# A change to a kernel

A Trainium2 kernel in Tile for eight cores. Each change is traced through the code before it is run; then its result is given, and at the end why.

## The inputs

From the reference program:

~~~python
D_MODEL = 1024
BATCH = 1
SEQ = 512
DEPTH = 2
D_MIX = D_MODEL
CHUNK = 128
A_GROUPS = 4
A_WIDTH = D_MIX // 4
A_HEAD = A_WIDTH // A_GROUPS
B_GROUPS = 4
B_WIDTH = D_MIX // 4
CONV_W = 3
C_HEADS = 4
C_WIDTH = D_MIX // 2
C_HEAD = C_WIDTH // C_HEADS
ROPE_BASE = 10000.0
D_PROJ = 2 * A_WIDTH + 3 * B_WIDTH + 4 * C_WIDTH
D_FF = 2816
MACARON = 0.5
EPS = 1e-6
kernel_name = "hybrid_gmlp_shortconv_retention_macaron"
_drawn_inputs = setup_float32
def setup_float32(seed: int = 0) -> dict:
    key = jax.random.key(0)
    ks = jax.random.split(key, 18)
    f32 = jnp.float32
    def w(k, shape, fan_in):
        return jax.random.normal(k, shape, f32) * (fan_in ** -0.5)
    def gain(k, shape):
        return 1.0 + 0.1 * jax.random.normal(k, shape, f32)
    return {
        "x": jax.random.normal(ks[0], (BATCH, SEQ, D_MODEL), f32),
        "ffn1_norm": gain(ks[1], (DEPTH, D_MODEL)),
        "ffn1_w_gate": w(ks[2], (DEPTH, D_MODEL, D_FF), D_MODEL),
        "ffn1_w_up": w(ks[3], (DEPTH, D_MODEL, D_FF), D_MODEL),
        "ffn1_w_down": w(ks[4], (DEPTH, D_FF, D_MODEL), D_FF),
        "mix_norm": gain(ks[5], (DEPTH, D_MODEL)),
        "w_in": w(ks[6], (DEPTH, D_MODEL, D_PROJ), D_MODEL),
        "gmlp_v_norm": gain(ks[7], (DEPTH, A_WIDTH)),
        "gmlp_w_s": w(ks[8], (DEPTH, A_GROUPS, CHUNK, CHUNK), CHUNK),
        "gmlp_b_s": 1.0 + 0.1 * jax.random.normal(ks[9], (DEPTH, A_GROUPS, CHUNK), f32),
        "conv_w": w(ks[10], (DEPTH, CONV_W, B_WIDTH), CONV_W),
        "ret_gn": gain(ks[11], (DEPTH, C_WIDTH)),
        "w_out": w(ks[12], (DEPTH, D_MIX, D_MODEL), D_MIX),
        "ffn2_norm": gain(ks[13], (DEPTH, D_MODEL)),
        "ffn2_w_gate": w(ks[14], (DEPTH, D_MODEL, D_FF), D_MODEL),
        "ffn2_w_up": w(ks[15], (DEPTH, D_MODEL, D_FF), D_MODEL),
        "ffn2_w_down": w(ks[16], (DEPTH, D_FF, D_MODEL), D_FF),
        "final_norm": gain(ks[17], (D_MODEL,)),
    }
def setup_float32(seed=0):
    import zlib
    import numpy as np
    out = dict(_drawn_inputs(seed))
    spreads = {}
    factors = {}
    for name, (base, spread) in spreads.items():
        noise = np.random.default_rng([zlib.crc32(name.encode()), seed]).standard_normal(out[name].shape)
        drawn = base * np.exp(spread * noise) if base else spread * noise
        out[name] = __import__('jax').numpy.asarray(drawn.astype(out[name].dtype))
    for name, factor in factors.items():
        out[name] = (out[name] * factor).astype(out[name].dtype)
    return out
def setup_inputs():
    return {k: jnp.asarray(v).astype(jnp.bfloat16) for k, v in setup_float32(0).items()}
~~~

## The kernel

This version passes the check below. Parts that the changes do not touch are left out, as marked.

~~~python
import contextlib
import math
import ml_dtypes
import numpy as np
import concourse.bass as bass
from concourse import mybir
BF = mybir.dt.bfloat16
F32 = mybir.dt.float32
ALU = mybir.AluOpType
ACT = mybir.ActivationFunctionType
SYNC = mybir.DependencyInfo(mybir.DependencyClass.Sync, mybir.DependencyReason.DATA)
NCORE = 8
S, D, FF = 512, 1024, 2816
FL = FF // NCORE
DEPTH = 2
NCH = 4
KT = D // 128
EPS = 1e-6
MT = [(0, 128), (128, 128), (256, 96)]
PW = 640
ALL8 = ("core_a", "core_b", "hbm")
def input_shard_spec():
    spec = {}
    for f in ("ffn1", "ffn2"):
        spec[f + "_w_gate"] = (None, None, ALL8)
        spec[f + "_w_up"] = (None, None, ALL8)
        spec[f + "_w_down"] = (None, ALL8, None)
    spec["w_in"] = (None, ALL8, None)
    return spec
def _consts():
    ident = np.eye(128, dtype=np.float64)
# ... lines 32 to 54 left out
    one = np.ones((128, 1))
# ... lines 56 to 58 left out
def _const_a():
    return _consts()[0]
def _const_b():
    return _consts()[1]
def _const_f32():
    ident16 = np.zeros((128, 16))
    ident16[:16] = np.eye(16)
    ones = np.ones((128, 128))
    neghalf = np.full((128, 1), -0.5)
    return np.ascontiguousarray(np.concatenate([ident16, ones, neghalf], axis=1).astype(np.float32))
def _const_core():
    out = np.zeros((NCORE, 128, 132), dtype=np.float64)
# ... lines 71 to 82 left out
LAT = {
    ("PE", "PE"): 0.0, ("PE", "DVE"): 0.2, ("PE", "ACT"): 0.22, ("PE", "POOL"): 0.2, ("PE", "SP"): 0.0, ("SP", "SP"): 0.0,
    ("DVE", "DVE"): 0.13, ("DVE", "ACT"): 0.15, ("DVE", "PE"): 0.25, ("DVE", "POOL"): 0.16,
    ("ACT", "ACT"): 0.13, ("ACT", "DVE"): 0.15, ("ACT", "PE"): 0.25, ("ACT", "POOL"): 0.16,
    ("POOL", "POOL"): 0.12, ("POOL", "DVE"): 0.1, ("POOL", "ACT"): 0.1, ("POOL", "PE"): 0.2, ("POOL", "DMA"): 0.5,
    ("DMA", "PE"): 0.47, ("DMA", "DVE"): 0.35, ("DMA", "ACT"): 0.35, ("DMA", "POOL"): 0.35, ("DMA", "SP"): 0.3,
    ("ACT", "ACT"): 0.13, ("SP", "DMA"): 1.5, ("ACT", "DMA"): 1.5,
    ("LP", "SP"): 0.95, ("LP", "PE"): 4.0, ("LP", "DVE"): 4.0, ("LP", "ACT"): 4.0, ("LP", "POOL"): 4.0,
    ("LD", "SP"): 0.95, ("LD", "PE"): 0.95, ("LD", "DVE"): 0.9, ("LD", "ACT"): 0.9, ("LD", "POOL"): 0.9,
}
eng_map = {k: k for k in ("PE", "ACT", "DVE", "POOL", "SP", "DMA")}
MAIN_AT = (
    (-7.7, -17.4, -1.2, -1.2),
    (-3.2, 4.7, 13.3, 16.5),
    (30.3, 32.0, 25.1, 38.2),
    (38.4, 41.4, 51.6, 52.4),
    (42.9, 55.2, 63.4, 65.4),
    (70.7, 72.5, 71.6, 69.3),
)
RAW = (0, 1, 2, 4, 5)
SPLIT = (0, 1, 2, 3)
def main_rank(stage):
    if stage[0] == "init":
        return 100.0 - stage[1]
    if stage[0] != "main":
        return -MAIN_AT[0][stage[1]]
    if stage[3:] and stage[1] == len(MAIN_AT) - 1:
        return -MAIN_AT[-1][0]
    return -MAIN_AT[stage[1]][stage[2]]
class Bank:
    def __init__(self, cls, shape, dtype):
        self.cls, self.shape, self.dtype = cls, shape, dtype
        self.left, self.t, self.idx, self.end, self.used = 0, None, None, 0.0, {}
class Node:
    __slots__ = ("eng", "dur", "deps", "fn", "banks", "chain", "tmin", "succ", "lp", "score", "end", "start",
                 "pending", "stage", "idx", "kind", "ctx")
class Sched:
    def __init__(self):
        self.nodes = []
        self.ctx = ("init", 0)
    def add(self, eng, dur, deps, fn=None, banks=(), chain=True, tmin=0.0, stage=None, kind=None):
        n = Node()
        n.kind = kind or eng
        n.ctx = self.ctx
        n.eng, n.dur, n.fn, n.banks, n.chain, n.tmin, n.stage = eng, dur, fn, banks, chain, tmin, stage
        n.deps = [d for d in deps if d is not None]
        n.succ, n.end, n.start, n.idx = [], None, None, len(self.nodes)
        for d in n.deps:
            d.succ.append(n)
        for b in banks:
            b.left += 1
        self.nodes.append(n)
        return n
    def run(self, classes, alloc):
        order = sorted(self.nodes, key=lambda n: n.idx)
        indeg = {n: len(n.deps) for n in order}
        topo = [n for n in order if not indeg[n]]
        for n in topo:
# ... lines 141 to 232 left out
        return max(n.end for n in order)
def kernel(tc, ins, outs):
    nc = tc.nc
    G = [list(range(NCORE))]
# ... lines 237 to 239 left out
    PE, ACTE, DVE, POOL, SP, DMA = "PE", "ACT", "DVE", "POOL", "SP", "DMA"
    NBLK = 3 * DEPTH
# ... lines 242 to 245 left out
    with contextlib.ExitStack() as es:
# ... lines 247 to 252 left out
        CLASSES = {"mm": 3, "dn": 2, "sm": 3}
        pools = {(c, i): es.enter_context(tc.psum_pool(name=f"p{c}{i}", bufs=1))
                 for c, k in CLASSES.items() for i in range(k)}
        def alloc(b):
            return pools[b.cls, b.idx].tile(b.shape, b.dtype, name=f"{b.cls}{b.idx}", tag="t")
        EN = mybir.EngineType
# ... lines 259 to 261 left out
        add = sc.add
        ca = cst.tile([128, ca_np.shape[1]], BF, name="ca")
        cb = cst.tile([128, cb_np.shape[1]], BF, name="cb")
        neghalf_t = cst.tile([128, 1], F32, name="neghalf")
        cc = cst.tile([128, 132], F32, name="cc")
        ident = ca[:, 0:128]
        sel1 = ca[:, 128:144]
        selh = ca[:, 144:160]
        ones_b = ca[:, 160:161]
# ... lines 271 to 273 left out
        neghalf = neghalf_t[:]
# ... lines 275 to 278 left out
        xs = [cst.tile([128, D], BF, name="xs0")]
        xown = cst.tile([64, D], BF, name="xown")
        gT = cst.tile([128, 7, KT], BF, name="gT")
        gTf = cst.tile([128, KT], F32, name="gTf")
        g8 = cst.tile([8, 7, 128], BF, name="g8")
        win = [wts.tile([128, KT, PW], BF, name=f"win{l}") for l in range(DEPTH)]
        wout = [wts.tile([128, D], BF, name=f"wout{l}") for l in range(DEPTH)]
        wsn = [cst.tile([128, 128], BF, name=f"wsn{l}") for l in range(DEPTH)]
        wsT = [cst.tile([128, 128], BF, name=f"wsT{l}") for l in range(DEPTH)]
        bsc = [cst.tile([128, 1], BF, name=f"bsc{l}") for l in range(DEPTH)]
        bsh = [cst.tile([128, 1], F32, name=f"bsh{l}") for l in range(DEPTH)]
        vgB = [cst.tile([128, 32], BF, name=f"vgB{l}") for l in range(DEPTH)]
        cwB = [cst.tile([128, 3, 32], BF, name=f"cwB{l}") for l in range(DEPTH)]
        gnc = [cst.tile([128, 1], BF, name=f"gnc{l}") for l in range(DEPTH)]
        gnf = [cst.tile([128, 1], F32, name=f"gnf{l}") for l in range(DEPTH)]
        recv = [xch.tile([128, D], BF, name=f"recv{n}") for n in range(NCH)]
        xTg = [xch.tile([128, NCORE, KT, 16], BF, name=f"xTg{n}") for n in range(NCH)]
        xT0 = [xch.tile([128, KT, 128], BF, name="xT00")]
        rsg = [[xch.tile([128, 1], F32, name=f"rsg{i}_{n}") for n in range(NCH)] for i in range(2)]
        last_mm = [None]
        all_loads, last_sp = [], []
        def load(o_, i_, kb, deps=(), tmin=0.0, paced=False, eng=SP):
            def fn():
                d = (nc.sync if eng == SP else nc.scalar).dma_start(out=o_() if callable(o_) else o_, in_=i_)
                if paced and last_mm[0] is not None:
                    tc.add_manual_dep(d.ins, last_mm[0].ins.name, SYNC, reason="pace")
            s = add(eng, 0.4 if eng == SP else 0.1, list(deps) + all_loads[-8:-7] + (last_sp[-1:] if eng == SP else []), fn,
                    tmin=tmin)
            if eng == SP:
                last_sp.append(s)
            all_loads.append(add(DMA, kb / 331.0, [s], kind="LP" if paced else "LD"))
            return all_loads[-1]
        ld = {}
        W = {}
        def ffn_loads(l, f, after=None, tmin=0.0, gap=0.0, mid=None):
            key = (l, f)
            def get(i):
                def g():
                    if key not in W:
                        W[key] = (
                            wff.tile([128, KT, 2, FL], BF, name="wgu"),
                            wff.tile([128, 3, D], BF, name="wd"),
                        )
                    return W[key][i]
                return g
# ... lines 324 to 326 left out
            def one(o_, i_, kb):
                out.append(load(o_, i_, kb, after or (), t[0], paced))
                t[0] += gap
# ... lines 330 to 342 left out
        wz = cst.tile([128, 512], BF, name="wz")
        wz_n = add(DVE, 0.2, [], lambda: nc.vector.memset(wz[:], 0.0))
        bW = Bank("mm", [128, 512], F32)
        def f_warm():
            for _ in range(7):
                nc.tensor.matmul(bW.t[:], wz[:, 0:128], wz[:], start=True, stop=True)
        add(PE, 3.0, [wz_n], f_warm, [bW])
        warm = cst.tile([128, 1], F32, name="warm")
# ... lines 351 to 355 left out
        GI = [2, 4, 1, 3, 5, 6]
        wraw = [None] * DEPTH
        wst = [None] * DEPTH
        def mix_win_load(l, deps=(), tmin=0.0, paced=False):
            def get():
                if wraw[l] is None:
                    wraw[l] = wts.tile([128, 3328], BF, name="wraw")
                return wraw[l]
            out = []
            for c0, c1 in ((1280, 2816), (0, 1280), (2816, 3328)):
                late = paced or (l == 0 and c0 != 1280)
                out.append(load((lambda c0=c0, c1=c1: get()[:, c0:c1]), ins["w_in"][l, :, c0:c1], (c1 - c0) * 0.256,
                                deps, tmin if late else 0.0, late))
                tmin += (c1 - c0) / 1000.0
            ld["win", l] = out
        def mix_small_loads(l, tmin=0.0, paced=False):
            out = []
            def one(o_, i_, kb):
                out.append(load(o_, i_, kb, (), tmin, paced))
# ... lines 375 to 384 left out
        sem_i = [0]
        def exchange(out_ap, in_ap, **kw):
            s_ = coll[0].sems[sem_i[0]]
            sem_i[0] += 1
            inc = coll[0].remote_dma_broadcast_einops(out_ap, in_ap, remote_sem=s_, **kw)
            coll[0].wait_inc(s_, inc, acquire=[out_ap])
        def add_exchange(deps, fn, kb=262):
            tr = add(POOL, 0.12, deps, fn)
            return add(DMA, 0.73 * kb / 262, [tr])
        def mix_win_stage(l, eng):
            def parts():
                r, t = wraw[l], wst[l]
                if t is None:
                    t = wst[l] = wts.tile([128, NCORE, PW], BF, name="wst")
# ... lines 399 to 422 left out
            for i, sz in enumerate(sizes):
                ne = nc.vector if eng == DVE else nc.gpsimd
                dur = 0.07 + sz / 3840.0 if eng == DVE else 0.06 + sz / 1000.0
                def fn(i=i, ne=ne):
                    o_, i_, _ = parts()[i]
                    ne.tensor_copy(o_, i_)
# ... lines 429 to 433 left out
        def mix_small_prep(l):
            bk = Bank("sm", [128, 128], BF)
            tmp = cst.tile([128, 128], BF, name=f"wstmp{l}")
# ... lines 437 to 449 left out
        def tile(nm, shape, dt, n):
            return act.tile(shape, dt, name=f"{nm}{n}")
        sc.ctx = ("init", 60)
        sc.ctx = ("init", 0)
        def gains(i0, i1, deps):
            bk = Bank("mm", [128, i1 - i0, KT], BF)
            def tr():
                for i in range(i0, i1):
                    nc.tensor.transpose(bk.t[:, i - i0, :], g8[:, i, :], ident[0:8, 0:8])
            p_ = add(PE, 0.06 * (i1 - i0), deps + [ld["ca"]], tr, [bk])
            return add(DVE, 0.1, [p_], lambda: nc.vector.tensor_copy(gT[:, i0:i1, :], bk.t[:]), [bk])
# ... lines 461 to 465 left out
        def rs_ap(b, n):
            return rsg[b % 2][n][:] if b or n else rs0[n][:]
        xres = [None] * NCH
        xres_n = {}
        def init_chunk(n):
            sc.ctx = ("init", n)
            T = {}
            def sq():
                T["junk"] = act.tile([128, D], BF, name="junk", tag=f"ob{n}")
                T["ss"] = tile("ss", [128, 1], F32, n)
                nc.scalar.activation(T["junk"][:], xs[n][:], ACT.Square, accum_out=T["ss"][:])
            a = add(ACTE, 1.04, [ld["x", n]], sq)
            def ms():
                T["ms"] = tile("ms", [128, 1], F32, n)
                nc.vector.tensor_scalar(T["ms"][:], T["ss"][:], 1.0 / D, EPS, ALU.mult, ALU.add)
            b = add(DVE, 0.07, [a], ms)
            def rs():
                rs0[n] = tile("rs", [128, 1], F32, n)
                nc.gpsimd.tensor_tensor(rs0[n][:], T["ms"][:], neghalf, ALU.pow)
# ... lines 485 to 489 left out
                def tr(q=q, bk=bk):
                    for k in range(2):
                        o = (2 * q + k) * 128
                        nc.tensor.transpose(bk.t[:, k, :], xs[n][:, o:o + 128], ident)
                e = add(PE, 0.2, [ld["x", n], ld["ca"]], tr, [bk])
                def ev(q=q, bk=bk):
                    if q < 3:
                        nc.vector.tensor_tensor(
                            xT0[n][:, 2 * q:2 * q + 2, :], bk.t[:],
                            gT[:, 0, 2 * q:2 * q + 2].unsqueeze(2).to_broadcast([128, 2, 128]), ALU.mult)
                    else:
                        for k in range(2):
                            nc.scalar.activation(xT0[n][:, 2 * q + k, :], bk.t[:, k, :], ACT.Copy,
                                                 scale=gTf[:, 2 * q + k:2 * q + k + 1])
                evs.append(add(DVE if q < 3 else ACTE, 0.34 if q < 3 else 0.5, [e, gain0_n, gainf_n], ev, [bk]))
            xready[0, n] = evs
        def init_own():
            sc.ctx = ("init", 1)
            T = {}
            bk = Bank("dn", [128, KT, 64], BF)
            def tr(h):
                for k in range(4 * h, 4 * h + 4):
                    nc.tensor.transpose(bk.t[:, k, :], xown[:, k * 128:(k + 1) * 128], ident[0:64, 0:64])
            tr_n = [add(PE, 0.2, ld["xown"] + [ld["ca"]], lambda h=h: tr(h), [bk]) for h in range(2)]
            def sq():
                T["junk"] = act.tile([64, D], BF, name="junk", tag="ob1")
                T["ss"] = act.tile([64, 1], F32, name="ssown")
                nc.scalar.activation(T["junk"][:], xown[:], ACT.Square, accum_out=T["ss"][:])
            a = add(ACTE, 1.04, ld["xown"], sq)
            def ms():
                T["ms"] = act.tile([64, 1], F32, name="msown")
                nc.vector.tensor_scalar(T["ms"][:], T["ss"][:], 1.0 / D, EPS, ALU.mult, ALU.add)
            b_ = add(DVE, 0.07, [a], ms)
            def rs():
                T["rs"] = act.tile([64, 1], F32, name="rsown")
                nc.gpsimd.tensor_tensor(T["rs"][:], T["ms"][:], neghalf[0:64, :], ALU.pow)
            c = add(POOL, 0.51, [b_, nh_n], rs)
            for n in range(NCH):
                sc.ctx = ("init", 1 + n)
                def cp(n=n):
                    xres[n] = xrp.tile([128, 128], F32, name=f"xres{n}")
                    nc.vector.tensor_copy(xres[n][:].rearrange("p (k r) -> p k r", r=16), bk.t[:, :, n * 16:(n + 1) * 16])
                def xg(n=n):
                    T["xg", n] = act.tile([128, KT, 16], BF, name=f"xg{n}", tag=f"xg{n}")
                    xo = T["xg", n][:].rearrange("p k r -> p (k r)").rearrange("p (r k) -> p k r", k=KT)
                    nc.vector.tensor_tensor(xo, bk.t[:, :, n * 16:(n + 1) * 16],
                                            gT[:, 0, :].unsqueeze(2).to_broadcast([128, KT, 16]), ALU.mult)
# ... lines 537 to 543 left out
        def xT_k(b, n, k):
            if b == 0 and n == 0:
                return xT0[n][:, k, :]
            return xTg[n][:].rearrange("p R k r -> p (R k r)").rearrange("p (r k) -> p r k", k=KT)[:, :, k]
        def mm(*a, **k):
            last_mm[0] = nc.tensor.matmul(*a, **k)
        def ffn(b, n, l, f):
            T = {}
# ... lines 552 to 559 left out
            def g_x(k0):
                def fn():
                    w = W[l, f][0]
                    for k in range(k0, k0 + 2):
                        mm(bx.t[:], xT_k(b, n, k), w[:, k, :, 256:352], start=(k == 0), stop=(k == KT - 1))
                return fn
            def g_w(bk, wi, j, k0):
                def fn():
                    w = W[l, f][0]
                    for k in range(k0, k0 + 4):
                        mm(bk.t[:, j, :], w[:, k, wi, j * 128:(j + 1) * 128], xT_k(b, n, k),
                           start=(k == 0 and (j == 0 or not woven)), stop=(k == KT - 1 and (j == 1 or not woven)))
                return fn
            def wblock(bk, wi, prev):
                for j in range(2):
                    for k0 in (0, 4):
                        prev = [add(PE, 0.268, prev + pcs[0:(k0 // 4 + 1) * q_], g_w(bk, wi, j, k0), [bk],
                                    chain=False, stage=stage)]
                return prev
            def xblock(prev):
                for k0 in range(0, KT, 2):
                    prev = [add(PE, 0.2, prev + pcs[0:(k0 // 4 + 1) * q_], g_x(k0), [bx], chain=False, stage=stage)]
                return prev
# ... lines 583 to 598 left out
            def silu_x():
                T["sx"] = tile("sx", [128, 96], BF, n)
                nc.scalar.activation(T["sx"][:], bx.t[:, 0, :], ACT.Silu, scale=rs_ap(b, n) if b in RAW else 1.0)
            sx = add(ACTE, 0.224 if b in RAW else 0.135, px + rready.get((b, n), []), silu_x, [bx])
            def mul_x():
                T["hx"] = tile("hx", [128, 96], BF, n)
                nc.vector.tensor_tensor(T["hx"][:], T["sx"][:], bx.t[:, 1, :], ALU.mult)
# ... lines 606 to 608 left out
            def get_h():
                if "h" not in T:
                    T["h"] = tile("h", [128, 3, 128], BF, n)
                return T["h"]
            h2 = add(ACTE, 0.16, [tx], lambda: nc.scalar.copy(get_h()[0:96, 2, :], bt.t[:]), [bt])
            def silu():
                T["sg"] = tile("sg", [128, 2, 128], BF, n)
                nc.scalar.activation(T["sg"][:], T["gs"][:] if b in RAW else bg.t[:], ACT.Silu)
            if b not in RAW:
                sg = add(ACTE, 0.265, pg, silu, [bg])
            else:
                def f_rb():
                    T["rb"] = tile("rb", [128, 1], BF, n)
                    nc.vector.tensor_copy(T["rb"][:], rs_ap(b, n))
                rb = add(DVE, 0.07, rready[b, n], f_rb)
                bR = Bank("sm", [128, 128], F32)
                rbm = add(PE, 0.14, [rb] + px, lambda: nc.tensor.matmul(
                    bR.t[:], T["rb"][:].to_broadcast([128, 128]), ident, start=True, stop=True), [bR])
                def f_rB():
                    T["rB"] = tile("rB", [128, 128], F32, n)
                    nc.scalar.copy(T["rB"][:], bR.t[:])
                rB = add(ACTE, 0.16, [rbm], f_rB, [bR])
                def f_gs():
                    T["gs"] = tile("gs", [128, 2, 128], F32, n)
                    nc.vector.tensor_tensor(T["gs"][:], bg.t[:], T["rB"][:].unsqueeze(1).to_broadcast([128, 2, 128]),
                                            ALU.mult)
                gs = add(DVE, 0.335, pg + [rB], f_gs, [bg])
                sg = add(ACTE, 0.31, [gs], silu)
            pu = pu0 if woven else wblock(bu, 1, pg)
            hh = add(DVE, 0.335, pu + [sg], lambda: nc.vector.tensor_tensor(
                get_h()[:, 0:2, :], T["sg"][:], bu.t[:], ALU.mult), [bu])
            def lhs(kk):
                mw = MT[kk][1]
                return T["h"][0:mw, kk, :], W[l, f][1][0:mw, kk, :]
            d = ld[l, f]["d"]
            partial_out(b, n, (2, 0, 1), lhs, {2: [h2, d[2]], 0: [hh, d[0]], 1: [hh, d[1]]}, False,
                        (lambda: rs_ap(b, n)) if b in RAW else None, rready.get((b, n), []))
        def partial_out(b, n, ks, lhs, kdeps, whole, scale=None, sdeps=()):
            T = {}
            cps = []
            xs_ = []
            for j in range(2):
                bk = Bank("dn", [128, 512], F32)
                prev = []
                for i, kk in enumerate(ks):
                    def fn(j=j, i=i, kk=kk, bk=bk):
                        a, w = lhs(kk)
                        mm(bk.t[:], a, w[:, j * 512:(j + 1) * 512], start=(i == 0), stop=(i == len(ks) - 1))
                    prev = [add(PE, 0.265, prev + kdeps[kk], fn, [bk])]
                def cp(o, w, e, j=j, bk=bk):
                    def fn():
                        if "ob" not in T:
                            T["ob"] = act.tile([128, D], BF, name=f"ob{n}", tag=f"ob{n}")
                        dst, src = T["ob"][:, j * 512 + o:j * 512 + o + w], bk.t[:, o:o + w]
                        if scale is None:
                            nc.vector.tensor_copy(dst, src) if e == DVE else nc.scalar.copy(dst, src)
                        elif e == DVE:
                            nc.vector.tensor_scalar(dst, src, scale(), None, ALU.mult)
                        else:
                            nc.scalar.activation(dst, src, ACT.Copy, scale=scale())
                    return fn
                prev = prev + list(sdeps)
                e = DVE if j == 0 and not whole else ACTE
                dur = (0.6 if e == DVE else 0.48) if scale is None else (0.66 if e == DVE else 0.57)
                cps.append(add(e, dur, prev, cp(0, 512, e), [bk]))
                if b == NBLK - 1 and n in SPLIT:
                    xs_.append(add_exchange(cps, lambda j=j: exchange(
                        recv[n][:, j * 512:(j + 1) * 512], T["ob"][:, j * 512:(j + 1) * 512],
                        rearrange="R (S a) f -> S (R a) f"), 131))
                    cps = []
            if not xs_:
                xs_.append(add_exchange(cps, lambda: exchange(recv[n][:], T["ob"][:], rearrange="R (S a) f -> S (R a) f")))
            reduce_norm(b, n, xs_)
        carry = {}
        def mixer(b, n, l):
            T = {}
            stage = ("main", b, n)
            b1 = Bank("mm", [128, 256], F32)
            b2 = Bank("mm", [128, 384], F32)
            first = list(xready[b, n]) + ld["winx", l][0:1]
            def group(bk, c0, c1, k0):
                def fn():
                    lh = xTg[n][:].rearrange("p R k r -> p (R k r)").rearrange("p (r k) -> p r k", k=KT)
                    for k in range(k0, k0 + 2):
                        mm(bk.t[:], lh[:, :, k], win[l][:, k, c0:c1], start=(k == 0), stop=(k == KT - 1))
                return fn
            pq = first
            for k0 in range(0, KT, 2):
                pq = [add(PE, 0.265, pq, group(b1, 0, 256, k0), [b1], chain=False, stage=stage)]
            pv = pq + ld["winx", l][1:2]
            for k0 in range(0, KT, 2):
                pv = [add(PE, 0.395, pv, group(b2, 256, 640, k0), [b2], chain=False, stage=stage)]
            raw = b in RAW
            rs_ = rsg[b % 2][n][:] if raw else 1.0
            rr = rready.get((b, n), [])
            ap = 0.09 if raw else 0.0
            def f_qk():
                T["qk"] = tile("qk", [128, 4, 64], BF, n)
                nc.scalar.activation(T["qk"][:], b1.t[:].rearrange("p (a f) -> p a f", f=64), ACT.Copy, scale=rs_)
            qk = add(ACTE, 0.265 + ap, pq + rr, f_qk, [b1])
            def f_t12():
                T["t12"] = tile("t12", [128, 2, 4, 64], BF, n)
                nc.vector.tensor_tensor(T["t12"][:], T["qk"][:].unsqueeze(1).to_broadcast([128, 2, 4, 64]),
                                        csn[:, :, n, :].unsqueeze(2).to_broadcast([128, 2, 4, 64]), ALU.mult)
            t12 = add(DVE, 0.337, [qk, ld["cb"]], f_t12)
            def f_rot():
                T["rot"] = tile("rot", [128, 2, 2, 64], BF, n)
                t1v = T["t12"][:, 0].rearrange("p (q h) f -> p q h f", h=2)
                t2v = T["t12"][:, 1].rearrange("p (q h) f -> p q h f", h=2)
                nc.vector.tensor_tensor(T["rot"][:, :, 0, :], t1v[:, :, 0, :], t2v[:, :, 1, :], ALU.subtract)
                nc.vector.tensor_tensor(T["rot"][:, :, 1, :], t1v[:, :, 1, :], t2v[:, :, 0, :], ALU.add)
            rot = add(DVE, 0.27, [t12], f_rot)
            def f_vb():
                T["vb"] = tile("vb", [128, 128], BF, n)
                nc.scalar.activation(T["vb"][:], b2.t[:, 0:128], ACT.Copy, scale=rs_)
            vb = add(ACTE, 0.16 + ap, pv + rr, f_vb, [b2])
            def f_sg():
                T["sgg"] = tile("sgg", [128, 64], BF, n)
                nc.scalar.activation(T["sgg"][:], b2.t[:, 128:192], ACT.Silu, scale=rs_)
            sgg = add(ACTE, 0.11 + ap, pv + rr, f_sg, [b2])
            def f_ab():
                T["ab"] = tile("ab", [128, 192], BF, n)
                nc.scalar.activation(T["ab"][:], b2.t[:, 192:384], ACT.Copy, scale=rs_)
            ab = add(ACTE, 0.215 + ap, pv + rr, f_ab, [b2])
            def f_x2():
                T["x2"] = tile("x2", [128, 96], BF, n)
                nc.scalar.activation(T["x2"][:], T["ab"][:, 0:96], ACT.Square, scale=math.sqrt(0.044715))
            x2 = add(ACTE, 0.173, [ab], f_x2)
            bT = Bank("sm", [128, 2, 128], BF)
            def f_tr():
                for q in range(2):
                    nc.tensor.transpose(bT.t[:, q, :], T["rot"][:, q, :, :], ident)
            tr = add(PE, 0.14, [rot], f_tr, [bT])
            def f_qkT():
                T["qkT"] = tile("qkT", [128, 2, 128], BF, n)
                nc.scalar.copy(T["qkT"][:], bT.t[:])
# ... lines 745 to 748 left out
            def f_scm():
                T["scm"] = tile("scm", [128, 128], BF, n)
                nc.vector.tensor_tensor(T["scm"][:], bS.t[:], decay, ALU.mult)
# ... lines 752 to 755 left out
                def f_vz():
                    T["vz"] = tile("vz", [128, 128], BF, n)
                    nc.vector.tensor_scalar(T["vz"][:], T["vb"][:], zeta, None, ALU.mult)
# ... lines 759 to 762 left out
                def f_sf():
                    T["sf"] = tile("sf", [128, 128], BF, n)
                    if n == 0:
                        nc.vector.tensor_copy(T["sf"][:], bK.t[:])
                    else:
                        nc.vector.scalar_tensor_tensor(T["sf"][:], prev["T"]["sf"][:], gamc, bK.t[:], ALU.mult, ALU.add)
# ... lines 769 to 771 left out
            def f_pr():
                nc.tensor.matmul(bR.t[:], T["scm"][:], T["vb"][:], start=True, stop=(n == 0))
                if n > 0:
                    nc.tensor.matmul(bR.t[:], T["qkT"][:, 0, :], prev["T"]["sf"][:], start=False, stop=True)
            pr = add(PE, 0.14, [scm, vb] + ([prev["sb"]] if n else []), f_pr, [bR])
            def f_st():
                T["st"] = tile("st", [128, 6], F32, n)
                nc.vector.bn_stats(T["st"][:], bR.t[:])
            def f_mv():
                T["mv"] = tile("mv", [128, 2], F32, n)
                nc.vector.bn_aggr(T["mv"][:], T["st"][:])
            def f_ve():
                T["ve"] = tile("ve", [128, 1], F32, n)
                nc.gpsimd.tensor_tensor(T["ve"][:], T["mv"][:, 1:2], epsc, ALU.add)
            def f_rc():
                T["rc"] = tile("rc", [128, 1], F32, n)
                nc.gpsimd.tensor_tensor(T["rc"][:], T["ve"][:], neghalf, ALU.pow)
            def f_yt():
                T["yt"] = tile("yt", [128, 64], F32, n)
                nc.vector.scalar_tensor_tensor(T["yt"][:], bR.t[:, 0:64], T["mv"][:, 0:1], T["sgg"][:],
                                               ALU.subtract, ALU.mult)
            def get_y():
                if "y" not in T:
                    T["y"] = tile("y", [128, 128], BF, n)
                return T["y"]
            def f_yc():
                nc.vector.tensor_scalar(get_y()[:, 64:128], T["yt"][:], T["rc"][:], None, ALU.mult)
# ... lines 799 to 804 left out
            def f_z():
                T["z"] = tile("z", [128, 32], BF, n)
                nc.gpsimd.tensor_tensor(T["z"][:], T["ab"][:, 128:160], T["ab"][:, 160:192], ALU.mult)
            def f_t4():
                T["t4"] = tile("t4", [128, 96], BF, n)
                nc.vector.scalar_tensor_tensor(T["t4"][:], T["x2"][:], 1.0, T["ab"][:, 0:96], ALU.add, ALU.mult)
            def f_z3():
                T["z3"] = tile("z3", [128, 3, 32], BF, n)
                nc.gpsimd.tensor_tensor(T["z3"][:], T["z"][:].unsqueeze(1).to_broadcast([128, 3, 32]), cwB[l][:], ALU.mult)
            def f_th():
                T["th"] = tile("th", [128, 96], BF, n)
                nc.scalar.activation(T["th"][:], T["t4"][:], ACT.Tanh, scale=math.sqrt(2.0 / math.pi))
            def f_z2():
                T["z2"] = tile("z2", [128, 96], F32, n)
                nc.vector.scalar_tensor_tensor(T["z2"][:], T["th"][:], 1.0, T["ab"][:, 0:96], ALU.add, ALU.mult)
            def f_st2():
                T["st2"] = tile("st2", [128, 6], F32, n)
                nc.vector.bn_stats(T["st2"][:], T["z2"][:, 32:96])
            def f_mv2():
                T["mv2"] = tile("mv2", [128, 2], F32, n)
                nc.vector.bn_aggr(T["mv2"][:], T["st2"][:])
            def f_ve2():
                T["ve2"] = tile("ve2", [128, 1], F32, n)
                nc.gpsimd.tensor_tensor(T["ve2"][:], T["mv2"][:, 1:2], cc[:, 131:132], ALU.add)
            def f_ra():
                T["ra"] = tile("ra", [128, 1], F32, n)
                nc.gpsimd.tensor_tensor(T["ra"][:], T["ve2"][:], neghalf, ALU.pow)
            def f_vn():
                T["vn"] = tile("vn", [128, 32], F32, n)
                nc.vector.scalar_tensor_tensor(T["vn"][:], T["z2"][:, 32:64], T["mv2"][:, 0:1], vgB[l][:],
                                               ALU.subtract, ALU.mult)
            def f_vnb():
                T["vnb"] = tile("vnb", [128, 32], BF, n)
                nc.scalar.activation(T["vnb"][:], T["vn"][:], ACT.Copy, scale=T["ra"][:])
# ... lines 839 to 855 left out
            def f_cv():
                terms = [(shift[i], T["z3"][:, i, :]) for i in range(3)]
                if n > 0:
                    terms += [(halo[i], prev["T"]["z3"][:, i, :]) for i in range(2)]
                for i, (m_, v_) in enumerate(terms):
                    nc.tensor.matmul(bB.t[:], m_, v_, start=(i == 0), stop=(i == len(terms) - 1))
            cv = add(PE, 0.14, [z3, ld["cb"], ld["ca"]] + ([prev["z3"]] if n else []), f_cv, [bB])
            yb = add(DVE, 0.1, [cv, ab], lambda: nc.vector.tensor_tensor(
                get_y()[:, 32:64], bB.t[:], T["ab"][:, 96:128], ALU.mult), [bB])
            carry[b, n] = {"T": T, "z3": z3}
            if kvn:
                carry[b, n]["sf"], carry[b, n]["sb"] = kvn
            bY = Bank("sm", [128, 128], BF)
            yTt = add(PE, 0.07, [ya, yb, yc], lambda: nc.tensor.transpose(bY.t[:], T["y"][:], ident), [bY])
            def f_yT():
                T["yT"] = tile("yT", [128, 128], BF, n)
                nc.scalar.copy(T["yT"][:], bY.t[:])
            yT = add(ACTE, 0.16, [yTt], f_yT, [bY])
            partial_out(b, n, (0,), lambda kk: (T["yT"][:], wout[l][:]), {0: [yT] + ld["prep", l]}, True)
        def reduce_norm(b, n, parts):
            T = {}
            sel = sel1 if b % 3 == 1 else selh
            bA = Bank("sm", [128, 128], F32)
            np_ = KT // len(parts)
            def f_red(j):
                for k in range(j * np_, (j + 1) * np_):
                    nc.tensor.matmul(bA.t[:, k * 16:(k + 1) * 16], recv[n][:, k * 128:(k + 1) * 128], sel,
                                     start=True, stop=True)
            red = [add(PE, 0.185 / len(parts), [p_], (lambda j=j: f_red(j)), [bA]) for j, p_ in enumerate(parts)]
            def f_xr():
                T["xr"] = xrp.tile([128, 128], F32, name=f"xres{n}")
                nc.vector.tensor_tensor(T["xr"][:], bA.t[:], xres[n][:], ALU.add)
                xres[n] = T["xr"]
            xr = add(DVE, 0.2, red + [xres_n[n]], f_xr, [bA])
            xres_n[n] = xr
            def f_sq():
                T["sq"] = tile("sq", [128, 128], BF, n)
                nc.scalar.activation(T["sq"][:], T["xr"][:], ACT.Square)
            sq = add(ACTE, 0.2, [xr], f_sq)
            last = b == NBLK - 1
            raw = b + 1 in RAW
            def f_xg():
                T["xg"] = act.tile([128, KT, 16], BF if raw or last else F32, name=f"xg{n}", tag=f"xg{n}")
                xo = T["xg"][:]
                if raw:
                    xo = xo.rearrange("p k r -> p (k r)").rearrange("p (r k) -> p k r", k=KT)
                (nc.vector if raw or last else nc.gpsimd).tensor_tensor(
                    xo, T["xr"][:].rearrange("p (k r) -> p k r", r=16),
                    gT[:, GI[b], :].unsqueeze(2).to_broadcast([128, KT, 16]), ALU.mult)
            xg = add(DVE if raw or last else POOL, 0.2 if raw or last else 0.36, [xr, gains_n, gain0_n], f_xg)
            if raw:
                xready[b + 1, n] = [add_exchange(
                    [xg], lambda: exchange(xTg[n][:], T["xg"][:], repeat="R p k r -> S p R k r"))]
            bB = Bank("sm", [16, 1], F32)
            def f_sk():
                T["sk"] = tile("sk", [128, 16], BF, n)
                with nc.allow_low_precision(reason="eight squares a partition, summed over 128 partitions in float32"):
                    nc.vector.tensor_reduce(T["sk"][:], T["sq"][:].rearrange("p (k r) -> p r k", r=16),
                                            mybir.AxisListType.X, ALU.add)
            def f_ssk():
                for k in range(KT):
                    nc.tensor.matmul(bB.t[:], T["sq"][:, k * 16:(k + 1) * 16], ones_b, start=(k == 0), stop=(k == KT - 1))
            if last and n in SPLIT:
                ss = add(PE, 0.2, [sq], f_ssk, [bB])
            else:
                sk = add(DVE, 0.2, [sq], f_sk)
                ss = add(PE, 0.1, [sk], lambda: nc.tensor.matmul(
                    bB.t[:], T["sk"][:], ones_b, start=True, stop=True), [bB])
            def f_ms():
                T["ms"] = tile("ms2", [16, 1], F32, n)
                nc.vector.tensor_scalar(T["ms"][:], bB.t[:], 1.0 / D, EPS, ALU.mult, ALU.add)
            ms = add(DVE, 0.07, [ss], f_ms, [bB])
            def f_rs():
                T["rs"] = tile("rs2f" if raw or last else "rs2", [16, 1], F32 if raw or last else BF, n)
                nc.gpsimd.tensor_tensor(T["rs"][:], T["ms"][:], neghalf[0:16, :], ALU.pow)
            rs = add(POOL, 0.51, [ms], f_rs)
            if raw:
                rready[b + 1, n] = [add_exchange(
                    [rs], lambda: exchange(rsg[(b + 1) % 2][n][:], T["rs"][:], repeat="R a f -> S (R a) f"), 40)]
                return
            if not last:
                bC = Bank("sm", [128, 16], F32)
                bc = add(PE, 0.14, [rs], lambda: nc.tensor.matmul(
                    bC.t[:], T["rs"][:].to_broadcast([16, 128]), ident[0:16, 0:16], start=True, stop=True), [bC])
                def f_xn():
                    T["xn"] = tile("xn", [128, KT, 16], BF, n)
                    xo = T["xn"][:]
                    xo = xo.rearrange("p k r -> p (k r)").rearrange("p (r k) -> p k r", k=KT)
                    nc.vector.tensor_tensor(xo, T["xg"][:], bC.t[:].unsqueeze(1).to_broadcast([128, KT, 16]), ALU.mult)
                xn = add(DVE, 0.2, [bc, xg], f_xn, [bC])
                xready[b + 1, n] = [add_exchange(
                    [xn], lambda: exchange(xTg[n][:], T["xn"][:], repeat="R p k r -> S p R k r"))]
                return
            cps = []
            for q in range(2):
                bk = Bank("sm", [16, 512], BF)
                def f_tr(q=q, bk=bk):
                    for k in range(4):
                        nc.tensor.transpose(bk.t[:, k * 128:(k + 1) * 128], T["xg"][:, 4 * q + k, :], ident)
                def f_cp(q=q, bk=bk):
                    if "fo" not in T:
                        T["fo"] = act.tile([16, D], BF, name="fo", tag=f"ob{n}")
                    dst = T["fo"][:, q * 512:(q + 1) * 512]
                    if q:
                        nc.vector.tensor_scalar(dst, bk.t[:], T["rs"][:], None, ALU.mult)
                    else:
                        nc.scalar.activation(dst, bk.t[:], ACT.Copy, scale=T["rs"][:])
                t_ = add(PE, 0.31, [xg], f_tr, [bk])
                cps.append(add(DVE if q else ACTE, 0.39 if q else 0.57, [t_, rs], f_cp, [bk]))
            fin = xTg[n][:].rearrange("p R k r -> p (R k r)")
            w = D // len(parts)
            for j in reversed(range(len(parts))):
                src = cps[j:j + 1] if len(parts) == 2 else cps
                g = add_exchange(src, lambda j=j: exchange(
                    fin[:, j * w:(j + 1) * w], T["fo"][:, j * w:(j + 1) * w], repeat="R a f -> S (R a) f"), 262 / len(parts))
                add(SP, 0.4, [g], lambda j=j: nc.sync.dma_start(
                    out=outs[0][0, n * 128:(n + 1) * 128, j * w:(j + 1) * w], in_=fin[:, j * w:(j + 1) * w]))
        def own_loads():
            ld["xown"] = [load(xown[n * 16:(n + 1) * 16, :], ins["x"][0, bass.ds(pid_a * 16 + n * 128, 16), :], 33, eng=ACTE)
                          for n in range(NCH)]
        ffn_loads(0, "ffn1", mid=own_loads)
        ld["g"] = []
        for i, nm in ((2, "mix_norm"), (4, "ffn2_norm")):
            ld["g"].append(load(g8[:, i:i + 2, :], ins[nm].rearrange("l (k p) -> k l p", p=128), 8))
        ld["g"].append(load(g8[:, 6, :], ins["final_norm"].rearrange("(k p) -> k p", p=128), 4))
        mix_win_load(0, tmin=12.0)
        ld["cb"] = load(cb[:], cb_d[:], 262)
        ld["cc"] = load(cc[:], cc_d[bass.ds(pid, 1)].rearrange("o p f -> (o p) f"), 70)
        mix_small_loads(0, tmin=14.0, paced=True)
        init_chunk(0)
        init_own()
# ... lines 987 to 993 left out
        t = ffn_loads(1, "ffn1", tmin=t, gap=GAP)
        mix_win_load(1, tmin=t, paced=True)
        mix_small_loads(1, tmin=t + 5.0, paced=True)
        sc.ctx = ("main", 3, 3)
        mix_win_stage(1, DVE)
        mix_small_prep(1)
        t += 10.0
        main_nodes = {}
        for b in range(NBLK):
            l, w = divmod(b, 3)
            if b == NBLK - 1:
                ffn_loads(1, "ffn2", after=main_nodes[0], tmin=t, gap=GAP)
            n0 = len(sc.nodes)
            for n in range(NCH):
                sc.ctx = ("main", b, n)
                if w == 1:
                    mixer(b, n, l)
                else:
                    ffn(b, n, l, "ffn1" if w == 0 else "ffn2")
            main_nodes[b] = [q for q in sc.nodes[n0:] if q.eng == PE and q.banks[0].cls in ("mm", "dn")]
        NS = 2 * (NCH - 1) + 2 * NCH * NBLK + NCH * (len(RAW) - 1) + 2 * DEPTH + 2 * len(SPLIT)
        coll[0] = es.enter_context(
            tc.collective(replica_groups=G, shared_outs=[t_[:] for t_ in recv + xTg + win + rsg[0] + rsg[1]], sems=NS))
        sc.nc = nc
        def filler(where, cnt):
            t_ = pools[where].tile([128, 128], F32, name=f"{where[0]}{where[1]}", tag="t")
            for _ in range(cnt):
                nc.tensor.matmul(t_[:], ident, ident, start=True, stop=True)
        sc.filler, sc.fill_after = filler, ld["ca"]
        total = sc.run(CLASSES, alloc)
        print("modelled", total)
~~~

## The check

Each version is built for the chip and then run in the instruction-level simulator with its race detector on. The run must end, and the outputs must be finite and agree with the reference within bounds. A version can fail by a data race, a semaphore race, a deadlock, NaN or inf, wrong values, a read of memory that it has not written, or a refusal by the build. The simulator fills memory that was never written with NaN and refuses most reads of bytes that still belong to an earlier tile. Tile gives a tile its slot at its first write; tiles of one tag take their slots in the order in which the code first writes them, while other ready work may be reordered; a deadlock over slots is found when the kernel is built.

## Change 1, to the kernel above

~~~diff
--- before.py
+++ after.py
@@ -100,7 +100,8 @@
     (70.7, 72.5, 71.6, 69.3),
 )
 RAW = (0, 1, 2, 4, 5)
-SPLIT = (0, 1, 2, 3)
+SPLIT = (2, 3)
+FLAT = (0, 1, 2)
 def main_rank(stage):
     if stage[0] == "init":
         return 100.0 - stage[1]
@@ -647,19 +648,22 @@
             T = {}
             cps = []
             xs_ = []
-            for j in range(2):
-                bk = Bank("dn", [128, 512], F32)
+            split = b == NBLK - 1 and n in SPLIT
+            fine = 2 if split and n == NCH - 1 else 1
+            for j in range(2 * fine):
+                w_ = 512 // fine
+                bk = Bank("mm" if fine == 2 and j % 2 else "dn", [128, w_], F32)
                 prev = []
                 for i, kk in enumerate(ks):
                     def fn(j=j, i=i, kk=kk, bk=bk):
                         a, w = lhs(kk)
-                        mm(bk.t[:], a, w[:, j * 512:(j + 1) * 512], start=(i == 0), stop=(i == len(ks) - 1))
-                    prev = [add(PE, 0.265, prev + kdeps[kk], fn, [bk])]
-                def cp(o, w, e, j=j, bk=bk):
+                        mm(bk.t[:], a, w[:, j * w_:(j + 1) * w_], start=(i == 0), stop=(i == len(ks) - 1))
+                    prev = [add(PE, 0.265 / fine, prev + kdeps[kk], fn, [bk])]
+                def cp(e, j=j, bk=bk):
                     def fn():
                         if "ob" not in T:
                             T["ob"] = act.tile([128, D], BF, name=f"ob{n}", tag=f"ob{n}")
-                        dst, src = T["ob"][:, j * 512 + o:j * 512 + o + w], bk.t[:, o:o + w]
+                        dst, src = T["ob"][:, j * w_:(j + 1) * w_], bk.t[:]
                         if scale is None:
                             nc.vector.tensor_copy(dst, src) if e == DVE else nc.scalar.copy(dst, src)
                         elif e == DVE:
@@ -668,12 +672,13 @@
                             nc.scalar.activation(dst, src, ACT.Copy, scale=scale())
                     return fn
                 prev = prev + list(sdeps)
-                e = DVE if j == 0 and not whole else ACTE
+                e = DVE if j % 2 == 0 and not whole else ACTE
                 dur = (0.6 if e == DVE else 0.48) if scale is None else (0.66 if e == DVE else 0.57)
-                cps.append(add(e, dur, prev, cp(0, 512, e), [bk]))
-                if b == NBLK - 1 and n in SPLIT:
-                    xs_.append(add_exchange(cps, lambda j=j: exchange(
-                        recv[n][:, j * 512:(j + 1) * 512], T["ob"][:, j * 512:(j + 1) * 512],
+                cps.append(add(e, dur if fine == 1 else 0.6 * dur, prev, cp(e), [bk]))
+                if split and j % fine == fine - 1:
+                    h_ = j // fine
+                    xs_.append(add_exchange(cps, lambda h_=h_: exchange(
+                        recv[n][:, h_ * 512:(h_ + 1) * 512], T["ob"][:, h_ * 512:(h_ + 1) * 512],
                         rearrange="R (S a) f -> S (R a) f"), 131))
                     cps = []
             if not xs_:
@@ -894,10 +899,11 @@
             sq = add(ACTE, 0.2, [xr], f_sq)
             last = b == NBLK - 1
             raw = b + 1 in RAW
+            flat = last and n in FLAT
             def f_xg():
                 T["xg"] = act.tile([128, KT, 16], BF if raw or last else F32, name=f"xg{n}", tag=f"xg{n}")
                 xo = T["xg"][:]
-                if raw:
+                if raw or flat:
                     xo = xo.rearrange("p k r -> p (k r)").rearrange("p (r k) -> p k r", k=KT)
                 (nc.vector if raw or last else nc.gpsimd).tensor_tensor(
                     xo, T["xr"][:].rearrange("p (k r) -> p k r", r=16),
@@ -906,7 +912,8 @@
             if raw:
                 xready[b + 1, n] = [add_exchange(
                     [xg], lambda: exchange(xTg[n][:], T["xg"][:], repeat="R p k r -> S p R k r"))]
-            bB = Bank("sm", [16, 1], F32)
+            NP = 128 if flat else 16
+            bB = Bank("sm", [NP, 1], F32)
             def f_sk():
                 T["sk"] = tile("sk", [128, 16], BF, n)
                 with nc.allow_low_precision(reason="eight squares a partition, summed over 128 partitions in float32"):
@@ -915,19 +922,26 @@
             def f_ssk():
                 for k in range(KT):
                     nc.tensor.matmul(bB.t[:], T["sq"][:, k * 16:(k + 1) * 16], ones_b, start=(k == 0), stop=(k == KT - 1))
-            if last and n in SPLIT:
+            if last and not flat:
                 ss = add(PE, 0.2, [sq], f_ssk, [bB])
             else:
                 sk = add(DVE, 0.2, [sq], f_sk)
+                if flat:
+                    def f_sk8():
+                        T["sk8"] = tile("sk8", [128, 128], BF, n)
+                        nc.vector.tensor_copy(T["sk8"][:].rearrange("p (r k) -> p r k", k=KT),
+                                              T["sk"][:].unsqueeze(2).to_broadcast([128, 16, KT]))
+                    sk = add(DVE, 0.14, [sk], f_sk8)
                 ss = add(PE, 0.1, [sk], lambda: nc.tensor.matmul(
-                    bB.t[:], T["sk"][:], ones_b, start=True, stop=True), [bB])
+                    bB.t[:], T["sk8"][:] if flat else T["sk"][:], ones_b,
+                    start=True, stop=True), [bB])
             def f_ms():
-                T["ms"] = tile("ms2", [16, 1], F32, n)
+                T["ms"] = tile("ms3" if flat else "ms2", [NP, 1], F32, n)
                 nc.vector.tensor_scalar(T["ms"][:], bB.t[:], 1.0 / D, EPS, ALU.mult, ALU.add)
             ms = add(DVE, 0.07, [ss], f_ms, [bB])
             def f_rs():
-                T["rs"] = tile("rs2f" if raw or last else "rs2", [16, 1], F32 if raw or last else BF, n)
-                nc.gpsimd.tensor_tensor(T["rs"][:], T["ms"][:], neghalf[0:16, :], ALU.pow)
+                T["rs"] = tile("rs3" if flat else "rs2f" if raw or last else "rs2", [NP, 1], F32 if raw or last else BF, n)
+                nc.gpsimd.tensor_tensor(T["rs"][:], T["ms"][:], neghalf[0:NP, :], ALU.pow)
             rs = add(POOL, 0.51, [ms], f_rs)
             if raw:
                 rready[b + 1, n] = [add_exchange(
@@ -945,6 +959,19 @@
                 xn = add(DVE, 0.2, [bc, xg], f_xn, [bC])
                 xready[b + 1, n] = [add_exchange(
                     [xn], lambda: exchange(xTg[n][:], T["xn"][:], repeat="R p k r -> S p R k r"))]
+                return
+            if flat:
+                bk = Bank("sm", [128, 128], BF)
+                t_ = add(PE, 0.08, [xg], lambda: nc.tensor.transpose(
+                    bk.t[:], T["xg"][:].rearrange("p k r -> p (k r)"), ident), [bk])
+                def f_fo():
+                    T["fo"] = act.tile([128, 128], BF, name="fo", tag=f"yT{n}")
+                    nc.vector.tensor_scalar(T["fo"][:], bk.t[:], T["rs"][:], None, ALU.mult)
+                fo = add(DVE, 0.2, [t_, rs], f_fo, [bk])
+                fin = xTg[n][:].rearrange("p R k r -> p R (k r)")
+                g = add_exchange([fo], lambda: exchange(fin, T["fo"][:], repeat="R p f -> S p R f"))
+                add(SP, 0.4, [g], lambda: nc.sync.dma_start(
+                    out=outs[0][0, n * 128:(n + 1) * 128, :].rearrange("(R r) (k f) -> (r k) R f", r=16, f=128), in_=fin))
                 return
             cps = []
             for q in range(2):
@@ -1011,7 +1038,7 @@
                 else:
                     ffn(b, n, l, "ffn1" if w == 0 else "ffn2")
             main_nodes[b] = [q for q in sc.nodes[n0:] if q.eng == PE and q.banks[0].cls in ("mm", "dn")]
-        NS = 2 * (NCH - 1) + 2 * NCH * NBLK + NCH * (len(RAW) - 1) + 2 * DEPTH + 2 * len(SPLIT)
+        NS = 2 * (NCH - 1) + 2 * NCH * NBLK + NCH * (len(RAW) - 1) + 2 * DEPTH + len(SPLIT) + len([n for n in SPLIT if n not in FLAT])
         coll[0] = es.enter_context(
             tc.collective(replica_groups=G, shared_outs=[t_[:] for t_ in recv + xTg + win + rsg[0] + rsg[1]], sems=NS))
         sc.nc = nc
~~~

### Trace

1. The hunks in order.
   - Constants: `SPLIT = (2, 3)`, and new `FLAT = (0, 1, 2)`. Chunk 2 is in both.
   - `partial_out`: `split`, `fine`, `w_`. Banks become `[128, w_]`, some of class "mm"; `cp` loses its offsets; the exchange moves under `j % fine == fine - 1` with index `h_`.
   - `f_xg`: the r-major order is also used when `flat`.
   - `bB` becomes `[NP, 1]`, with new tile `sk8` and new names `ms3`, `rs3`.
   - New flat output path: one transpose into an "sm" bank, `fo` `[128, 128]` under tag `yT{n}`, one exchange into `xTg[n]`, one store.
   - `NS`: the last term changes.

2. Loops of `partial_out`. For b < 5, or b = 5 with n = 0, 1: `split` is False, `fine` = 1, `w_` = 512, j = 0, 1, both banks "dn". No exchange is issued inside the loop, so `if not xs_` sends the whole of `ob`. For n = 2, b = 5: `fine` = 1, the condition `j % 1 == 0` holds for both j, and h_ = 0, 1. For n = 3: `fine` = 2, `w_` = 256, j = 0..3, banks dn, mm, dn, mm. At j = 1, `cps` holds j = 0 and 1 and h_ = 0 covers columns 0..511; at j = 3, h_ = 1 covers 512..1023. Four slices of 256 cover `ob` exactly.

3. Does a late-bound name go wrong? `fn` and `cp` bind `j` and `bk` as defaults; the exchange lambda binds `h_=h_`. `w_` is free but never changes within one call. `add` copies the deps with a comprehension, so `cps = []` afterwards drops nothing. Closed.

4. Engines and PSUM for n = 3. A `[128, 256]` fp32 tile is 1 KiB per partition, inside one 2 KiB bank. Each group starts with `start=(i == 0)`; the Trainium skill says such a start clears the bits of the whole bank on the quadrants written. Could that break another open group? Pools are one per (class, index) with `bufs=1`, padded to a bank, so each live group has its own bank. `e` is DVE for j = 0, 2 and ACT for j = 1, 3: different banks, and disjoint columns of `ob`.

5. Can the borrowed "mm" banks lock up? There are three. The j = 1 and j = 3 groups begin with kk = 2, which needs only `h2`; `h2` follows `tx` and `mul_x`, so that chunk's `bx` has had its reads. In the worst case both groups hold two "mm" banks while waiting for `hh`, which needs `bu`. If the gate is evaluated first, `bg` is freed by `gs`, which needs `pg` and `rB`; `rB` comes from an "sm" bank, so `bu` can then get the third bank. In the woven case both `bg` and `bu` are needed together. Whether that order can be chosen depends on `run` and on part of `ffn`, which are left out. The printed lines show no forced cycle: the borrowed groups are late, and a bank is picked by a scheduler that tracks `left`. This stays a small residual risk.

6. Semaphore count. Init uses 2 × 3 = 6; partials and results 2 × 4 × 6 = 48; the raw scale exchanges for b + 1 in 1, 2, 4, 5 are 16; `2 * DEPTH` = 4 for the weight stages. Extra partial halves: n = 2, 3, so 2. Extra result halves: n = 3 only, because n = 2 returns from the flat path with one exchange, so 1. The new term is `len(SPLIT)` = 2 plus 1 = 3; total 77, equal to use. Each `exchange` takes its own `sems[sem_i[0]]`, so no two exchanges share one.

7. `reduce_norm` for n = 2 with two parts: `np_` = 4, k = 0..3 after the first half and 4..7 after the second, matching h_ = 0 and 1. For n = 0, 1: one part, `np_` = 8. `xr` depends on all of `red`.

8. Layout of `xg` when flat. The view `"p (r k) -> p k r"` puts (k, r) at column r·8 + k. At r = 0, k = 1 that is column 1; at r = 15, k = 7 it is 127. The transpose takes the flat 128 columns, so row r·8 + k of `bk` holds feature k·128 + p at column p. Output and input are both BF, and 128 bf16 are an even run of 256 bytes from a bank start, the form in which the Trainium skill says a 2-byte transpose lands each element at its own address.

9. Does the scale match the row? `sk[p, r]` sums squares over k. `sk8` is viewed `"p (r k) -> p r k"` and filled from `sk` broadcast over k, so column r·8 + k carries token r. The matmul with `ones_b` gives bB row r·8 + k = sum of squares of token r. `ms3` and `rs3` are `[128, 1]`, with `neghalf[0:128]` full size. `tensor_scalar` multiplies row by row. Row 9 is r = 1, k = 1: token 1 both ways. For n = 3, `last and not flat` keeps `f_ssk`, `[16, 1]`, `rs2f`; that row is r, as its old path needs. For b < 5, `flat` is False and `NP` = 16.

10. New operands. `f_rs` on GpSimd reads SBUF only; `f_ms` on DVE reads PSUM. `f_fo` has one PSUM tensor and an SBUF fp32 scalar, and writes SBUF bf16. `sk8` is an SBUF copy. All are legal. `sk8` is written by `f_sk8` before the matmul whose deps hold that node. The names `sk80`, `ms30`, `rs30` clash with no printed name.

11. Is `fo` under `yT{n}` a reuse before its reader ends? The b = 4 `yT` has the same shape and dtype; its readers are the `wout` matmuls whose partials precede block 5 of the chunk through reduction and exchange. The slot is first written by `f_fo` after that, so it is free if the tag is shared, and is merely a new 256-byte slot if not.

12. Remote write to `xTg[n]` while another core still reads it? Block 5 matmuls read `xTg[n]` through `xT_k`. `fo` follows `xr`, which needs `recv[n]` from every core; each core's `ob` needs its `hh` and `h2`, hence all its reads of `xTg[n]`. So every core has finished. For n = 2 the second half is also awaited by `red`.

13. Exchange and store. `fin` is `[128, 8, 128]`; `"R p f -> S p R f"` places core R's rows at `fin[:, R, :]`, the same form as `"R p k r -> S p R k r"`. All 8 slots are written before the store, since `wait_inc` acquires `fin`. The DRAM view `"(R r) (k f) -> (r k) R f"` has strides r = 1024, k = 128, R = 16384, f = 1; r and k merge because 8 × 128 = 1024, giving `[[128,128],[16384,8],[1,128]]`. Row r·8 + k, slot R goes to token n·128 + 16R + r, feature 128k + f, agreeing with the `xown` rows. The store has 1024 runs of 256 bytes over 128 partitions, far below the Trainium skill's limit of 65,535 descriptors per engine. The partition walk is dim 0 on the SBUF side.

14. Weighing. No fault found. The riskiest new access is the remote write of `fo` into `xTg[n]` in the new row order; it is closed by `xr` depending on `red` and by the store's `"(r k) R f"` view matching `sk8` and `xg`. What remains is the "mm" bank borrowing of step 5, whose scheduler lines are not printed. A pass is forecast.

Verdict before the run: it passes the check (chance of passing: 88 in 100).

### Result

The version passed the check.

## Why change 1 passed

A near version was refused by the build:

~~~text
AssertionError: matmul: the stationary operand (lhsT) lowers to [[16, 128], [1, 16], [0, 8]], which must be a [K, M] pattern with exactly one free dimension (got 3 dims including the partition dim); slice or rearrange lhsT so its free dims merge (the compiler back end: "RHS AP can only have one free dimension")
~~~

From that version to this one:

~~~diff
--- before.py
+++ after.py
@@ -927,6 +927,12 @@
             else:
                 sk = add(DVE, 0.2, [sq], f_sk)
+                if flat:
+                    def f_sk8():
+                        T["sk8"] = tile("sk8", [128, 128], BF, n)
+                        nc.vector.tensor_copy(T["sk8"][:].rearrange("p (r k) -> p r k", k=KT),
+                                              T["sk"][:].unsqueeze(2).to_broadcast([128, 16, KT]))
+                    sk = add(DVE, 0.14, [sk], f_sk8)
                 ss = add(PE, 0.1, [sk], lambda: nc.tensor.matmul(
-                    bB.t[:], T["sk"][:].unsqueeze(2).to_broadcast([128, 16, KT]) if flat else T["sk"][:], ones_b,
+                    bB.t[:], T["sk8"][:] if flat else T["sk"][:], ones_b,
                     start=True, stop=True), [bB])
             def f_ms():
~~~

The place most likely to break is the 128-row sum of squares. The flat path wants `bB` as `[128, 1]`, so the stationary operand must repeat each token's sum KT = 8 times.

The near version passed `T["sk"][:].unsqueeze(2).to_broadcast([128, 16, KT])` directly. Its message shows `[[16, 128], [1, 16], [0, 8]]`: steps 1 and 0 do not merge, which leaves two free dims where the builder demands exactly one. That rule comes from the message.

Here `f_sk8` lets VectorE do the repeat into `sk8`, and the matmul takes `T["sk8"][:]`, a dense 128-column row. Broadcast as such is not refused: `T["rb"][:].to_broadcast([128, 128])` has a single free dim and stands in the passing kernel.

The value holds too. Column r·8 + k of `sk8` carries token r; the transposed `xg` row r·8 + k carries token r, feature block k; the store's `"(R r) (k f) -> (r k) R f"` view sends that row back. The added `sk` node makes the matmul follow the copy. The simulator run settles nothing about the chip.

The trace in hindsight. Step 5's "needs only `h2`" is too narrow, since `2: [h2, d[2]]` also makes the kk = 2 matmul wait for the load `d[2]`. Steps 8, 9 and 13 decide the values: row 9 is token 1, block 1, and the store has 128 × 8 = 1024 runs of 256 bytes. Step 6 recounts: 6 + 48 + 16 + 4 + 2 + 1 = 77, though the init and weight-stage exchanges it counts are in left-out lines. Step 10 passes over the point where the near version broke: it calls `sk8` a legal SBUF copy and does not check the matmul's stationary operand for its free dims. Step 5 rests on left-out lines of `run` and `ffn`; the pass settles that this build found no deadlock over the borrowed "mm" banks.

When a change feeds a broadcast or rearranged view to a matmul as its stationary operand, write out its steps and counts and check that the free dims merge into one; otherwise slice or rearrange it so that they do, or materialise the repeat first, as `sk8` does.
